# A change to a kernel

A Trainium2 kernel in raw Bass. Each change is traced through the code before it is run; then its result is given, and at the end why.

## The inputs

From the reference program:

~~~python
D_MODEL = 1024
BATCH = 1
SEQ = 1024
DEPTH = 2
DEC_BATCH = 8
DEC_SEQ = 8
PAST_LEN = 1024
PAGE_SIZE = 128
N_EVEN = (DEPTH + 1) // 2
N_ODD = DEPTH // 2
H_A = 8
HD_A = 64
W_A = H_A * HD_A
H_B = 8
BW_B = 64
W_B = H_B * BW_B
CONV_B = 4
C_LRU = 8.0
H_C = 8
CW_C = 128
W_C = H_C * CW_C
CHUNK = 128
D_FF = 3 * D_MODEL
CONV_F = 3
Q_BLOCK = 128
EPS = 1e-6
D_IN_EVEN = 3 * W_A + 2 * W_B
kernel_name = "stickbreak_rglru_chunkmlp_convffn_step"
~~~

The reference program's inputs, by name, type and shape:

~~~text
x_prompt: float32 [1, 1024, 1024]
x_sample: float32 [8, 8, 1024]
cache_k: float32 [1, 80, 128, 8, 64]
cache_v: float32 [1, 80, 128, 8, 64]
state_lru_h: float32 [1, 8, 512]
state_lru_conv: float32 [1, 8, 3, 512]
state_ffn_conv: float32 [2, 8, 2, 3072]
page_table: int32 [8, 8]
g_mix: float32 [2, 1024]
g_ffn: float32 [2, 1024]
w_in_even: float32 [1, 1024, 2560]
g_q: float32 [1, 64]
g_k: float32 [1, 64]
sb_bias: float32 [1, 8]
w_conv_lru: float32 [1, 4, 512]
b_conv_lru: float32 [1, 512]
w_rgate: float32 [1, 8, 64, 64]
b_rgate: float32 [1, 8, 64]
w_igate: float32 [1, 8, 64, 64]
b_igate: float32 [1, 8, 64]
lru_lambda: float32 [1, 8, 64]
w_out_even: float32 [1, 1024, 1024]
w_in_odd: float32 [1, 1024, 2048]
g_v: float32 [1, 1024]
w_spatial: float32 [1, 8, 128, 128]
b_spatial: float32 [1, 8, 128]
w_out_odd: float32 [1, 1024, 1024]
w_gate: float32 [2, 1024, 3072]
w_up: float32 [2, 1024, 3072]
w_ffn_conv: float32 [2, 3, 3072]
b_ffn_conv: float32 [2, 3072]
w_down: float32 [2, 3072, 1024]
~~~

## The kernel

This version passes the check below. Parts that the changes do not touch are left out, as marked.

~~~python
from contextlib import ExitStack
import concourse.bass as bass
from concourse import mybir
F32 = mybir.dt.float32
F32R = mybir.dt.float32r
BF16 = mybir.dt.bfloat16
ACT = mybir.ActivationFunctionType
ALU = mybir.AluOpType
P = 128
D = 1024
KT = D // P
SEQ = 1024
NSEQ, SLEN = 8, 8
NS = NSEQ * SLEN
CH = 364
T = 3 * CH
USED = SEQ + NS
# ... lines 18 to 20 left out
FT = FF // P
# ... lines 22 to 42 left out
class Weights:
    def __init__(self, nc, ctx):
        self.raw = ctx.enter_context(nc.sbuf_tensor("w_raw", [P, 2, D], F32))
        self.hi = ctx.enter_context(nc.sbuf_tensor("w_hi_part", [P, 2, D], F32R))
        self.lo = ctx.enter_context(nc.sbuf_tensor("w_lo_part", [P, 2, D], F32R))
# ... lines 48 to 71 left out
    def split_lo(self, pool, n, par, hi=None, dst=None):
# ... lines 73 to 82 left out
def chunk(c):
    return slice(c * CH, min((c + 1) * CH, USED))
def halves(tile):
    return tile.rearrange("p (h n) -> p h n", h=2)
def width(c):
    return chunk(c).stop - chunk(c).start
def dense(pe, bank, pairs, x_ready=None, freed=None):
    last = len(pairs) - 1
    mm = None
# ... lines 92 to 101 left out
class Core:
    def __init__(self, nc, ctx, dram):
        self.nc, self.dram = nc, dram
        def sb(name, shape, dt=F32):
            return ctx.enter_context(nc.sbuf_tensor(name, shape, dt))
        self.x = sb("x_residual", [P, KT, T])
        self.rb = sb("rms_scale", [P, T])
        self.ident = sb("identity", [P, P])
        self.ones = sb("all_ones", [P, P])
        self.par = sb("params", [P, 76])
        self.w = Weights(nc, ctx)
        self.ps = ctx.enter_context(nc.psum_tensor("psum_all", [P, 8, 512], F32))
# ... lines 114 to 116 left out
    def even_constants(self, ctx):
        def sb(name, shape, dt=F32):
            return ctx.enter_context(self.nc.sbuf_tensor(name, shape, dt))
# ... lines 120 to 144 left out
        self.core, self.xs, self.prow, self.crow, self.hrow, self.sm = core, xs, prow, crow, hrow, sm
# ... lines 146 to 185 left out
        core, w, const_ready, masks_ready = self.core, self.core.w, self.const_ready, self.masks_ready
# ... lines 187 to 211 left out
        core, xs = self.core, self.xs
# ... lines 213 to 231 left out
        core = self.core
# ... lines 233 to 265 left out
        core = self.core
# ... lines 267 to 280 left out
        core, sm, exp_ready = self.core, self.sm, self.exp_ready
# ... lines 282 to 312 left out
class Norm:
    def __init__(self, core, ctx, tag, act_hi, act_lo, sums, squares, gain):
        self.core, self.hi, self.lo, self.sums, self.sq, self.gain = core, act_hi, act_lo, sums, squares, gain
        def sem(name):
            return core.sem(name + tag)
        self.s_hi, self.s_lo, self.s_sq = sem("xn_hi"), sem("xn_lo"), sem("squares")
        self.s_sum, self.s_mm, self.s_root, self.s_rb = sem("sq_sums"), sem("sum_mm"), sem("roots"), sem("rb_ready")
# ... lines 320 to 324 left out
    def squares_act(self, act):
        for k in range(KT):
            if k >= 3:
                act.wait_ge(self.s_sum, k - 2)
            dst = self.sums[:, :] if k == 0 else self.sq[k % 2]
            act.activation(dst, self.core.x[:, k, :], ACT.Square).then_inc(self.s_sq, 1)
    def split_dve(self, dve):
        for k in range(KT):
            dve.wait_ge(self.s_hi, k + 1)
            dve.scalar_tensor_tensor(self.lo[:, k, :], self.core.x[:, k, :], self.gain(k),
                                     self.hi[:, k, :].bitcast(F32), ALU.mult, ALU.subtract).then_inc(self.s_lo, 1)
    def sums_dve(self, dve):
        for k in range(1, KT):
            dve.wait_ge(self.s_sq, k + 1)
            if k > 1:
                dve.wait_ge(self.s_sum, k - 1)
            dve.tensor_tensor(self.sums[:, :], self.sums[:, :], self.sq[k % 2], ALU.add).then_inc(self.s_sum, 1)
    def sums_pe(self, pe):
        pe.wait_ge(self.s_sum, KT - 1)
        for c in range(3):
            if c == 2:
                pe.wait_ge(self.s_root, 1)
            pe.matmul(self.core.ps[:, 6 + c % 2, 0:CH], self.core.ones[:, :], self.sums[:, c * CH:(c + 1) * CH],
                      start=True, stop=True).then_inc(self.s_mm, 1)
    def roots_act(self, act, first):
        act.preload_act_table_set("natural_log_exp_and_others")
        first(act)
        for c in range(3):
            act.wait_ge(self.s_mm, c + 1)
            act.activation(self.core.rb[:, c * CH:(c + 1) * CH], self.core.ps[:, 6 + c % 2, 0:CH], ACT.Ln,
                           scale=1.0 / D, bias=EPS).then_inc(self.s_root, 1)
        act.wait_ge(self.s_root, 3)
        act.activation(self.core.rb[:, :], self.core.rb[:, :], ACT.Exp, scale=-0.5).then_inc(self.s_rb, 1)
    def scale_dve(self, dve):
        dve.wait_ge(self.s_rb, 1)
# ... lines 360 to 382 left out
        for kind, which in items:
# ... lines 384 to 430 left out
def slot_order(step, slot, units):
# ... lines 432 to 434 left out
    turned = [("T", u - 1, 0), ("T", u - 1, 1)] if u > 0 else []
# ... lines 436 to 443 left out
        self.bank, self.before, self.at, self.emptied, self.edges = {}, {}, {}, {}, []
# ... lines 445 to 496 left out
def phase_even(core, mix, k_sample, spill):
    core.phase = "_even"
    nc, dr, w = core.nc, core.dram, core.w
    units = attention_units()
    banks = BankTable(units)
    NU, PER = len(units), len(SIDE)
    KEYS, NEW = PAGES * PAGE, PAGES * PAGE + SLEN
    with ExitStack() as ctx:
        def sb(name, shape, dt=F32):
            return ctx.enter_context(nc.sbuf_tensor(name, shape, dt))
# ... lines 507 to 544 left out
        with ExitStack() as rows:
            def row_buffer(name, shape):
                return rows.enter_context(nc.sbuf_tensor(name, shape, F32))
# ... lines 548 to 591 left out
        def wait_filled(eng, key):
            eng.wait_ge(filled, banks.at[key])
# ... lines 594 to 728 left out
        def _(pe):
            def free(key):
                if banks.before[key]:
                    wait_emptied(pe, banks.before[key])
# ... lines 733 to 784 left out
            def logits(u):
                pair, qb, lo, n, diagonal, _, _ = units[u]
                if u % PER == 0:
                    pe.wait_ge(normed, 2 * pair + 2)
                for h in range(2):
# ... lines 790 to 792 left out
                    mm = pe.matmul(bank(key, 0, n), mix[b:b + HD, pair, qb * P:(qb + 1) * P],
                                   kt[pair % 2][b:b + HD, lo:lo + n], start=True, stop=not diagonal,
                                   skip_group_check=True)
                    if not diagonal:
                        mm.then_inc(filled, 1)
                if diagonal:
                    for h in range(2):
                        pe.matmul(bank(("L", u, h), n - P, n), core.ident16[:, :], core.unseen[:, :], start=False,
                                  stop=True, skip_group_check=True).then_inc(filled, 1)
            def weights(u):
                n = units[u][3]
                for h in range(2):
# ... lines 805 to 807 left out
                    if not units[u][4]:
                        pe.wait_ge(edged, banks.edges[u] - 1 + h)
# ... lines 810 to 814 left out
            def values(u):
                pair, qb, lo, n, _, opens, closes = units[u]
# ... lines 817 to 847 left out
            def cached_logits(s):
# ... lines 849 to 852 left out
                for h in range(2) if s < NSEQ - 1 else (1, 0):
# ... lines 854 to 857 left out
                    for c in range(4):
                        mm = pe.matmul(core.ps[32 * c:32 * c + 32, 3 + h, :], qd[:, c, s, :],
                                       ktr[:, c, h * 512:(h + 1) * 512], start=a == 0, stop=a == 1,
                                       skip_group_check=True)
                mm.then_inc(qk_done, 1)
            def new_logits():
# ... lines 864 to 869 left out
                for s in range(NSEQ):
                    for c in range(4):
                        mm = pe.matmul(core.ps[32 * c:32 * c + 32, 7, (s // 2) * 8:(s // 2) * 8 + 8], qd[:, c, s, :],
                                       k_sample[:, c, SLEN * s:SLEN * (s + 1)], start=False, stop=s == NSEQ - 1,
                                       skip_group_check=True)
# ... lines 875 to 976 left out
        def _(act):
# ... lines 978 to 983 left out
            def sigmoids(u, by_head):
# ... lines 985 to 987 left out
                if u >= 2:
                    wait_filled(act, ("T", u - 2, 1))
                    act.wait_ge(scanned, 2 * u)
                    if not units[u - 1][4]:
                        act.wait_ge(edged, banks.edges[u - 1])
# ... lines 993 to 1072 left out
            def side(key):
# ... lines 1074 to 1092 left out
                elif kind in ("qs", "ks"):
# ... lines 1094 to 1097 left out
                    act.activation(nb[:, a:b], lane(key), ACT.Ln, scale=1.0 / HD, bias=EPS).then_inc(read_act, 1)
# ... lines 1099 to 1179 left out
        def _(dve):
# ... lines 1181 to 1213 left out
            def evacuate(key):
# ... lines 1215 to 1226 left out
                dve.tensor_tensor(dst, lane(key), core.rb[:, a:b], ALU.mult).then_inc(read_dve, 1)
# ... lines 1228 to 1414 left out
class Squares:
    def __init__(self, core, tag, sq, banks):
        self.core, self.sq, self.sum_banks = core, sq, banks
        def sem(name):
            return core.sem(name + tag)
        self.s_sq, self.s_sum, self.s_mm, self.s_root, self.s_rb = (
            sem(n) for n in ("squares", "sq_sums", "sum_mm", "roots", "rb_ready"))
    def square(self, act, m):
        if m >= 2:
            act.wait_ge(self.s_sum, m - 1)
        act.activation(halves(self.core.rb[:, 0:USED]) if m == 0 else self.square_at(m),
# ... lines 1426 to 1431 stand in the diff
        pool.wait_ge(self.s_sq, m + 1)
        if m > 1:
            pool.wait_ge(self.s_sum, m - 1)
        total = halves(self.core.rb[:, 0:USED])
        pool.tensor_tensor(total, total, self.square_at(m), ALU.add).then_inc(self.s_sum, 1)
    def sums_pe(self, pe, which):
        for c in which:
            pe.wait_ge(self.s_sum, KT - 1)
            if c == 2:
                pe.wait_ge(self.s_root, 1)
            pe.matmul(self.core.ps[:, self.sum_banks + c % 2, 0:width(c)], self.core.ones[:, :], self.core.rb[:, chunk(c)],
                      start=True, stop=True).then_inc(self.s_mm, 1)
    def roots_act(self, act, which=(0, 1, 2)):
        if 0 in which:
# ... lines 1446 to 1452 stand in the diff
        act.wait_ge(self.s_root, 3)
        act.activation(self.core.rb[:, 0:USED], self.core.rb[:, 0:USED], ACT.Exp, scale=-0.5).then_inc(self.s_rb, 1)
    def scale_dve(self, dve):
        dve.wait_ge(self.s_rb, 1)
class Lead(Squares):
    def __init__(self, core, tag, operand, sq, gain, ffn):
        super().__init__(core, tag, sq, 6)
        self.hi, self.lo, self.gain, self.ffn = operand[:, :, 0, :], operand[:, :, 1, :], gain, ffn
        self.s_hi, self.s_lo = core.sem("xn_hi" + tag), core.sem("xn_lo" + tag)
    def tile_act(self, act, m):
        act.wait_ge(*self.ffn.residual_done(m))
        if m == 0:
            act.wait_ge(*self.ffn.x_lo_done(3, 6))
        elif m >= 3:
            act.wait_ge(self.ffn.product, self.ffn.done(JOBS - 1, 0 if m == 3 else 1))
        act.activation(self.hi[:, m, :], self.core.x[:, m, 0:USED], ACT.Copy, scale=self.gain(m)).then_inc(self.s_hi, 1)
        self.square(act, m)
    def tile_dve(self, dve, m):
        dve.wait_ge(self.s_hi, m + 1)
        dve.scalar_tensor_tensor(self.lo[:, m, :], self.core.x[:, m, 0:USED], self.gain(m),
                                 self.hi[:, m, :].bitcast(F32), ALU.mult, ALU.subtract).then_inc(self.s_lo, 1)
    def operand_ready(self, pe, k):
        pe.wait_ge(self.s_lo, k + 1)
class FfnParams:
    def __init__(self, core, layer, scratch, par, state, rows_free):
        self.core, self.layer, self.par, self.state, self.rows_free = core, layer, par, state, rows_free
# ... lines 1479 to 1492 left out
    def turn(self, pe):
        ps, ident = self.core.ps, self.core.ident
# ... lines 1495 to 1499 left out
        ps = self.core.ps
# ... lines 1501 to 1504 left out
class Output:
    def __init__(self, core, tag, src, operand, weight, ffn, params, flip):
        self.core, self.src, self.hi, self.lo = core, src, operand[:, :, 0, :], operand[:, :, 1, :]
        self.weight, self.ffn, self.params, self.flip = weight, ffn, params, flip
# ... lines 1509 to 1516 left out
    def job_done(self, m):
        return self.core.w.used, self.n0 + m + 3 - self.skew
    def sync(self, sp):
        w, n0 = self.core.w, self.n0
        for m in range(2, KT):
# ... lines 1522 to 1531 stand in the diff
            self.ffn.add_squares(pool, m)
    def tensor(self, pe, banks_free=None):
        w, n0 = self.core.w, self.n0
        def step(k):
            pe.wait_ge(self.lo_ready, k + 1)
        for m in range(KT):
# ... lines 1538 to 1543 left out
            dense(pe, self.bank(m), [(w.hi[:, par, k * P:(k + 1) * P], w.lo[:, par, k * P:(k + 1) * P],
# ... lines 1545 to 1548 left out
    def split_act(self, act, k):
        act.activation(self.hi[:, k, :], self.src[:, k, 0:USED], ACT.Copy).then_inc(self.hi_ready, 1)
# ... lines 1551 to 1561 left out
    def vector(self, dve):
        for m in range(KT):
# ... lines 1564 to 1568 left out
            dve.tensor_tensor(tile, tile, self.bank(m)[:, :, 0:CH], ALU.add).then_inc(self.evac, 1)
# ... lines 1570 to 1573 left out
HALF = USED // 2
HB = HALF // 2
PAIRS = FT // 2
JOBS1 = 2 * PAIRS
ROUNDS, QUARTERS = 4, 4
JOBS2 = ROUNDS * QUARTERS
JOBS = JOBS1 + JOBS2
B21, B11, T1, T2, B22, NT4, T3 = range(7)
SPILL_AT = (1, 0, 3, 4, 2, 5, 6)
class Ffn(Squares):
# ... lines 1584 to 1588 left out
    def __init__(self, core, layer, mem, buf, params, banks, hidden, spill):
        tag = f"_ffn{layer}"
        super().__init__(core, tag, mem.sq, banks["d"])
        self.core, self.layer, self.mem, self.buf, self.params = core, layer, mem, buf, params
        self.banks, self.hidden, self.spill = banks, hidden, spill
        dr = core.dram
        self.w_gate, self.w_up, self.w_down = dr["w_gate"][layer], dr["w_up"][layer], dr["w_down"][layer]
        (self.product, self.act_out, self.dve_out, self.w_hi, self.w_lo, self.b_hi, self.b_lo) = (
            core.sem(n + tag) for n in ("product", "act_out", "dve_out", "block_w_hi", "block_w_lo", "b_hi", "b_lo"))
# ... lines 1598 to 1604 left out
        (self.x_hi, self.x_lo, self.rows_tr, self.rows_copied, self.stored) = (
            core.sem(n + tag) for n in ("piece_hi", "piece_lo", "rows_tr", "rows_copied", "stored"))
# ... lines 1607 to 1616 left out
        self.raw_even = core.w.raw[:, :, :].rearrange("p s m -> p (s m)")
        self.out = None
    @staticmethod
    def done(n, i):
        return 7 * n + (Ffn.OPENING.index(i) if n == 0 else i) + 1
    def x_out(self, eng, q):
# ... lines 1623 to 1628 stand in the diff
    def residual_done(self, m):
        return self.dve_out, self.residual_count(m)
    def x_lo_done(self, r, i):
        return self.x_lo, 7 * r + i + 1
    def gain(self, m):
        return self.core.g_ffn(self.layer, m)
    @staticmethod
    def depth(n):
        return 4 if n < JOBS1 else 3
    def raw(self, n):
        cols = 512 * self.depth(n)
# ... lines 1640 to 1646 stand in the diff
        return 8 * n + self.SUM_ORDER[which]
    def lo_ready(self, n, i):
        if i in (0, 1, 5):
            return self.w_lo, 3 * n + (0, 1, 5).index(i) + 1
        return self.w_dve, 8 * n + self.SUM_LO_ORDER[i]
    def sums(self, n, which):
        return self.core.ps[:, 6 if which in ("S1", "S4") else 7, 0:P * self.depth(n)].rearrange("p (q c) -> p q c", c=P)
# ... lines 1654 to 1688 left out
    def raw_free(self, eng, n):
        eng.wait_ge(*self.lo_ready(n, 5))
        eng.wait_ge(self.w_dve, self.sum_count(n, "S3"))
# ... lines 1692 to 1694 left out
    def spill_tile(self, sp, m):
        sp.wait_ge(self.out.evac, m + 1)
        sp.dma_start(self.spill[:, m, :], self.core.x[:, m, :]).then_inc(self.x_moved[m // 2], 16)
# ... lines 1698 to 1727 left out
    def sync(self, sp):
        self.x_out(sp, 1)
        sp.wait_ge(self.sum_lead, self.T_MADE[NT4][1])
# ... lines 1731 to 1751 left out
        sp.wait_ge(*self.x_lo_done(0, B21))
# ... lines 1753 to 1757 left out
        sp.wait_ge(self.hc, 16 * PAIRS)
        self.reload(sp, 2)
        sp.wait_ge(self.hu0, 16 * PAIRS)
        sp.wait_ge(self.hu1, 16 * PAIRS)
# ... lines 1762 to 1782 left out
    def block_sum(self, dve, n, which):
        done = self.sum_count(n, which)
        if which == "S1":
            dve.wait_ge(self.w_in[n % 2], 16 * (n // 2 + 1))
            if n:
                dve.wait_ge(*self.lo_ready(n - 1, 4))
            else:
                dve.wait_ge(self.params.copied, 2)
            x, y, op = self.part(n, 0, 1), self.part(n, 1, 1), ALU.add
        elif which == "S2":
            dve.wait_ge(self.w_dve, done - 1)
            x, y, op = self.sums(n, "S1"), self.part(n, 0, 0), ALU.subtract
        elif which == "S4":
            dve.wait_ge(*self.lo_ready(n, 2))
            x, y, op = self.part(n, 1, 0), self.sums(n, "S2"), ALU.subtract
        else:
            dve.wait_ge(*self.lo_ready(n, 3))
            x, y, op = self.part(n, 0, 0), self.part(n, 0, 1), ALU.subtract
        dve.tensor_tensor(self.sums(n, which), x, y, op).then_inc(self.w_dve, 1)
    def block_lo(self, eng, n, i):
        eng.wait_ge(self.w_hi, 7 * n + i + 1)
        eng.tensor_tensor(self.block(n, i, 1).rearrange("p (q c) -> p q c", c=P), self.source(n, i),
                          self.block(n, i, 0).bitcast(F32).rearrange("p (q c) -> p q c", c=P), ALU.subtract
                          ).then_inc(self.lo_ready(n, i)[0], 1)
    def gate_scale(self, pool, t, r):
        pool.wait_ge(self.gelu_ready, 2 * t + r + 1)
        pool.tensor_tensor(self.conv[:, r, :], self.conv[:, r, :], self.core.rb[:, 0:USED], ALU.mult
                           ).then_inc(self.gr_ready, 1)
    def piece_lo(self, eng, r, i):
        eng.wait_ge(self.x_hi, 7 * r + i + 1)
        eng.tensor_tensor(self.operand(JOBS1, i, 1), self.piece(7 * r + i),
                          self.operand(JOBS1, i, 0).bitcast(F32), ALU.subtract
                          ).then_inc(self.x_lo, 1)
    def gpsimd(self, pool, behind=None):
        self.block_lo(pool, 0, 0)
        self.block_lo(pool, 0, 1)
        self.add_squares(pool, KT - 2)
        self.block_lo(pool, 0, 5)
        for n in range(JOBS):
            t = n // 2
            up, last = n < JOBS1 and n % 2, n == JOBS - 1
# ... lines 1824 to 1840 stand in the diff
                behind(n - (JOBS - QUARTERS))
    def multiply(self, pe, n, i, x_low=None):
        name, first = self.GROUPS[i]
        b = self.banks[name]
        depth = self.depth(n)
# ... lines 1846 to 1848 left out
        mm = None
# ... lines 1850 to 1857 left out
    def opening(self, pe):
# ... lines 1859 to 1867 left out
        made_first(T1)
        pe.wait_ge(self.b_lo, 11)
        pe.wait_ge(*self.lo_ready(0, 0))
        self.multiply(pe, 0, 0)
        pe.wait_ge(self.b_lo, 12)
# ... lines 1873 to 1882 stand in the diff
        self.opening(pe)
        for n in range(1, JOBS):
            m = n - JOBS1
            dve = 3 * n if n < JOBS1 else 3 * JOBS1 + 7 * m
            for i in range(7):
                pe.wait_ge(*self.lo_ready(n, i))
                if n < JOBS1:
                    if i == 0:
                        pe.wait_ge(self.act_out, 4 * n)
                    elif i == 1:
                        pe.wait_ge(self.dve_out, dve)
                    elif i == 3:
                        pe.wait_ge(self.dve_out, dve + 1)
                    elif i == 4:
                        pe.wait_ge(self.act_out, 4 * n + 2)
                    elif i == 6:
                        pe.wait_ge(self.act_out, 4 * n + 3)
                else:
                    if i == 0 and m == 0:
                        pe.wait_ge(self.act_out, 4 * JOBS1)
                    elif i in (0, 1):
                        pe.wait_ge(self.dve_out, dve - 1 + i)
                    elif i in (3, 4, 6):
# ... lines 1906 to 1923 stand in the diff
                if behind and m >= JOBS2 - QUARTERS:
                    behind(m - (JOBS2 - QUARTERS), i)
    def turn_state_rows(self, pe):
        pe.wait_ge(self.gc_ready, FT)
        for g in range(6):
            mm = pe.transpose(self.core.ps[0:72, self.banks["d"] + g // 4, (g % 4) * P:(g % 4 + 1) * P],
                              self.mem.pk[:, 4 * g:4 * g + 4, :].rearrange("p q c -> p (q c)"), self.core.ident[:, :])
        mm.then_inc(self.rows_tr, 1)
    def state_rows_act(self, act):
        act.wait_ge(self.rows_tr, 1)
        for a, n in ((0, 4), (4, 2)):
            act.copy(self.rows[:, a:a + n, :], self.core.ps[0:72, self.banks["d"] + a // 4, 0:n * P]
                     .rearrange("p (g c) -> p g c", c=P)).then_inc(self.rows_copied, 1)
    def block_hi(self, act, n, i):
# ... lines 1938 to 1940 left out
        if i not in (0, 1, 5):
            act.wait_ge(self.w_dve, self.sum_count(n, ("", "", "S2", "S4", "S4", "", "S3")[i]))
        act.activation(self.block(n, i, 0).rearrange("p (q c) -> p q c", c=P), self.source(n, i), ACT.Copy
                       ).then_inc(self.w_hi, 1)
    def copy_out(self, act, n, i):
        t = n // 2
        r, h, name = {0: (0, 0, "d"), 2: (1, 1, "bb"), 3: (0, 1, "a"), 5: (1, 0, "d")}[i]
        act.wait_ge(self.product, self.done(n, i))
        if t:
            if n % 2 == 0:
                act.wait_ge(self.gc_ready, 2 * t - 1 + r)
            else:
                act.wait_ge(self.hsum, 4 * t)
                act.wait_ge(self.hu1 if r else self.hu0, 16 * t)
        elif n == 0:
            self.x_out(act, 0)
            act.wait_ge(self.sum_lead, self.T_MADE[NT4][0])
        else:
            self.x_out(act, 3)
            act.wait_ge(self.b_lo, 12)
            act.wait_ge(self.sum_lead, self.T_MADE[NT4][3])
        act.copy(self.half(self.target(n, r), h).rearrange("p (h n) -> p h n", h=2), self.group(name)
                 ).then_inc(self.act_out, 1)
# ... lines 1964 to 1972 left out
    def conv_first(self, act, t, r):
        f, par = 2 * t + r, self.params.par
        gb, gc, xs = self.g[:, r, :], self.conv[:, r, :], self.mem.xs[:, r]
        act.wait_ge(self.g_ready, f + 1)
        if t:
            act.wait_ge(self.hc, 16 * t)
        else:
            self.x_out(act, 2)
        act.activation(gc, gb[:, 2:2 + USED], ACT.Identity, scale=par[:, f + 2 * FT:f + 2 * FT + 1],
                       bias=par[:, f + 3 * FT:f + 3 * FT + 1]).then_inc(self.conv_act, 1)
        act.copy(self.mem.pk[:, f, 0:2], gb[:, SEQ:SEQ + 2])
        act.copy(self.mem.pk[:, f, 2:18].rearrange("p (s j) -> p s j", j=2),
                 gb[:, 2 + SEQ:2 + USED].rearrange("p (s t) -> p s t", t=SLEN)[:, :, SLEN - 2:SLEN])
        act.copy(xs[:, :, 0:2], self.params.state[:, f, :].rearrange("p (s j) -> p s j", j=2))
        act.copy(xs[:, :, 2:2 + SLEN], gb[:, 2 + SEQ:2 + USED].rearrange("p (s t) -> p s t", t=SLEN)
                 ).then_inc(self.conv_act, 1)
    def gelu(self, act, t, r):
        act.wait_ge(self.gc_ready, 2 * t + r + 1)
        act.activation(self.conv[:, r, :], self.conv[:, r, :], ACT.Gelu_apprx_tanh).then_inc(self.gelu_ready, 1)
# ... lines 1992 to 2005 left out
    def opening_act(self, act):
# ... lines 2007 to 2013 left out
        act.wait_ge(self.s_sum, KT - 3)
        self.block_hi(act, 0, 4)
        act.wait_ge(self.out.freed, 2)
        self.even_copy(act, T3, 0, 1)
        self.even_copy(act, T3, 1, 1)
        self.sum_hi(act, T1)
        self.even_copy(act, T3, 2, 1)
        self.even_copy(act, T3, 3, 1)
        self.square(act, KT - 2)
        act.wait_ge(*self.out.job_done(KT - 1))
        self.block_hi(act, 0, 5)
        self.tile_hi(act, KT - 1)
# ... lines 2026 to 2050 stand in the diff
            t, m = n // 2, n - JOBS1
            r, p = m // QUARTERS, m % QUARTERS
            for i in range(7):
                if n < JOBS1 and i in (0, 2, 3, 5):
                    self.copy_out(act, n, i)
                if (n, i) == (JOBS1, 0):
# ... lines 2057 to 2072 stand in the diff
                    for k in self.FIRST_PIECES.get((n - JOBS1, i), ()):
                        self.piece_hi(act, 0, k)
                elif n >= JOBS1 and p == QUARTERS - 1 and r < ROUNDS - 1:
                    self.piece_hi(act, r + 1, i)
                if (n, i) == (JOBS1 - 1, 5):
                    self.gelu(act, t, 1)
                if m == 1 and i == 3:
                    self.state_rows_act(act)
                if behind and n >= JOBS - QUARTERS:
                    behind(n - (JOBS - QUARTERS), i)
    def tile_dve(self, dve, m):
        for which, (i, h) in enumerate(((B21, 0), (B22, 1)) if m % 2 else ((B11, 0),)):
# ... lines 2085 to 2090 left out
    def t3_sum(self, dve, q):
        dve.wait_ge(self.act_lead, self.T3_COPIED[q])
        dve.scalar_tensor_tensor(self.temp(T3)[:, q], self.half(self.core.x[:, 2 * q + 1, :], 1), self.gain(2 * q + 1),
                                 self.temp(T3)[:, q], ALU.mult, ALU.subtract).then_inc(self.sum_lead, 1)
    def t2_sum(self, dve, q):
        dve.wait_ge(self.out.freed, 3)
        dve.wait_ge(self.sum_lead, self.T_MADE[T3][q])
        dve.scalar_tensor_tensor(self.temp(T2)[:, q], self.half(self.core.x[:, 2 * q, :], 0), self.gain(2 * q),
                                 self.temp(T3)[:, q], ALU.mult, ALU.add).then_inc(self.sum_lead, 1)
    def t1_sum(self, dve, q):
        dve.wait_ge(self.act_lead, self.T1_COPIED[q])
        dve.scalar_tensor_tensor(self.temp(T1)[:, q], self.half(self.core.x[:, 2 * q, :], 1), self.gain(2 * q),
                                 self.temp(T1)[:, q], ALU.mult, ALU.subtract).then_inc(self.sum_lead, 1)
    def nt4_sum(self, dve, q):
        dve.wait_ge(self.sum_lead, self.T_MADE[T2][q])
# ... lines 2106 to 2108 left out
    def sum_lo(self, dve, i):
        dve.wait_ge(self.act_lead, self.T_HI[i])
        if i != T1:
            dve.wait_ge(self.sum_lead, self.T_MADE[NT4][3])
# ... lines 2113 to 2127 left out
    def opening_dve(self, dve):
# ... lines 2129 to 2132 left out
        self.tile_lo(dve, KT - 1, 1, B22, 1)
# ... lines 2134 to 2136 left out
            self.nt4_sum(dve, q)
        self.add_out(dve, 0, 1)
        self.sum_lo(dve, T2)
        self.sum_lo(dve, NT4)
        self.block_lo(dve, 0, 6)
        self.add_out(dve, 0, 4)
# ... lines 2143 to 2176 stand in the diff
        if i == 6:
            dst = self.target(n, 1).rearrange("p (c h n) -> p c h n", c=2, h=2)
            src = self.group("a").unsqueeze(1).to_broadcast((P, 2, 2, HB))
        else:
            dst = self.half(self.target(n, 0), i == 4).rearrange("p (h n) -> p h n", h=2)
            src = self.group("a" if i == 1 else "bb")
        dve.tensor_tensor(dst, dst, src, ALU.add).then_inc(self.dve_out, 1)
    def scale_gate(self, dve, t, r):
        dve.wait_ge(self.dve_out, 6 * t + 2 + r)
        g = self.g[:, r, 2:2 + USED]
        dve.tensor_tensor(g, g, self.core.rb[:, 0:USED], ALU.mult).then_inc(self.g_ready, 1)
    def conv_tap(self, dve, o, t, r, j):
        f, par = 2 * t + r, self.params.par
        gb, gc = self.g[:, r, :], self.conv[:, r, :]
        if j:
            dve.wait_ge(self.conv_act, 2 * f + 1)
        else:
            o.after()
        o.did(dve.scalar_tensor_tensor(gc, gb[:, j:j + USED], par[:, f + FT * j:f + FT * j + 1], gc, ALU.mult, ALU.add))
    def conv_samples(self, dve, o, t, r):
        f, par, xs = 2 * t + r, self.params.par, self.mem.xs[:, r]
        def tap(j):
            return par[:, f + FT * j:f + FT * j + 1]
        gcs = self.conv[:, r, SEQ:USED].rearrange("p (s t) -> p s t", t=SLEN)
        dve.wait_ge(self.conv_act, 2 * f + 2)
        o.after()
        o.did(dve.tensor_scalar(gcs, xs[:, :, 2:2 + SLEN], tap(2), tap(3), ALU.mult, ALU.add))
        o.after()
        o.did(dve.scalar_tensor_tensor(gcs, xs[:, :, 1:1 + SLEN], tap(1), gcs, ALU.mult, ALU.add))
        o.after()
        dve.scalar_tensor_tensor(gcs, xs[:, :, 0:SLEN], tap(0), gcs, ALU.mult, ALU.add).then_inc(self.gc_ready, 1)
    def hidden_tile(self, dve, t, r):
        dve.wait_ge(self.gr_ready, 2 * t + r + 1)
        dve.wait_ge(self.dve_out, 3 * (2 * t + 1) + 2 + r)
        dve.tensor_tensor(self.u[:, r, :], self.u[:, r, :], self.conv[:, r, :], ALU.mult).then_inc(self.hid, 1)
    def hidden_sum(self, eng, t, i):
        b11, b12, b21, b22 = (self.half(self.u[:, r, :], h) for r in range(2) for h in range(2))
        t1, t2, nt4, t3 = (self.half(self.conv[:, r, :], h) for r in range(2) for h in range(2))
        dst, x, y, op, count = {T1: (t1, b12, b11, ALU.subtract, 0), T3: (t3, b22, b12, ALU.subtract, 1),
                                T2: (t2, t3, b11, ALU.add, 2), NT4: (nt4, b21, t2, ALU.subtract, 3)}[i]
        eng.wait_ge(self.hid, 2 * t + (1 if i == T1 else 2))
        eng.wait_ge(self.hsum, 4 * t + count)
        eng.tensor_tensor(dst, x, y, op).then_inc(self.hsum, 1)
    def add_residual(self, dve, n, i):
        m = n - JOBS1
        base, p = 3 * JOBS1 + 7 * m, m % QUARTERS
        top, low = self.core.x[:, 2 * p, :], self.core.x[:, 2 * p + 1, :]
        if m < QUARTERS and i == 0:
            dve.wait_ge(self.x_moved[p], 64)
        dve.wait_ge(self.product, self.done(n, i))
        if i in (1, 4, 6):
            dve.wait_ge(self.dve_out, base + {1: 1, 4: 4, 6: 6}[i])
        if i == 6:
            dst = low[:, 0:USED].rearrange("p (c h n) -> p c h n", c=2, h=2)
            src = self.group("a").unsqueeze(1).to_broadcast((P, 2, 2, HB))
        else:
            tile, h = ((top, 0), (top, 0), (low, 1), (top, 1), (top, 1), (low, 0))[i]
            dst = self.half(tile, h).rearrange("p (h n) -> p h n", h=2)
            src = self.group(self.GROUPS[i][0])
        dve.tensor_tensor(dst, dst, src, ALU.add).then_inc(self.dve_out, 1)
    def vector(self, dve, behind):
        o = Order(dve, self.dve_step)
# ... lines 2239 to 2263 stand in the diff
            self.conv_tap(dve, o, t, 0, 1)
            self.add_out(dve, u, 1)
            self.conv_tap(dve, o, t, 0, 0)
            self.conv_samples(dve, o, t, 0)
            self.block_lo(dve, u + 1, 2)
            self.block_sum(dve, u + 1, "S4")
            self.conv_tap(dve, o, t, 1, 1)
            self.block_lo(dve, u + 1, 3)
            self.block_sum(dve, u + 1, "S3")
            self.conv_tap(dve, o, t, 1, 0)
            self.conv_samples(dve, o, t, 1)
            self.add_out(dve, u, 4)
            self.block_lo(dve, u + 1, 4)
            if last:
                self.piece_lo(dve, 0, B21)
                self.piece_lo(dve, 0, B11)
            else:
                self.hidden_tile(dve, t, 0)
# ... lines 2282 to 2315 stand in the diff
            self.block_sum(dve, n, "S2")
    def next_lo(self, dve, n, i):
        if n < JOBS and i in (2, 3, 4, 6):
# ... lines 2319 to 2348 stand in the diff
        self.turned, self.act_copied, self.dve_copied, self.s_turned, self.s_copied, self.s_stored = (
            core.sem(n + "_rows") for n in ("turned", "act_copied", "dve_copied", "s_turned", "s_copied", "s_stored"))
        self.stored = [core.sem(f"stored{k}_rows") for k in range(3)]
    def tensor(self, pe, m):
        pe.wait_ge(*self.ffn.residual_done(m))
        if m < KT - 2:
            n = JOBS - QUARTERS + 1 + m // 2
            pe.wait_ge(self.ffn.dve_out, 3 * JOBS1 + 7 * (n - JOBS1) + (5 if m % 2 else 1))
        elif m == KT - 2:
            pe.wait_ge(self.ffn.dve_out, self.ffn.residual_count(KT - 1) - 1)
        for t in range(8):
            mm = pe.transpose(self.core.ps[:, self.bank(m) + t // 4, (t % 4) * P:(t % 4 + 1) * P],
                              self.core.x[:, m, t * P:(t + 1) * P], self.core.ident[:, :])
            if t % 4 == 3:
                mm.then_inc(self.turned, 1)
# ... lines 2364 to 2374 left out
    def scalar(self, act, m):
        if m == 0:
            act.wait_ge(*self.ffn.x_lo_done(3, 6))
        self.buffer_free(act, m)
        act.wait_ge(self.turned, 2 * m + 1)
# ... lines 2380 to 2386 left out
    def vector(self, dve, m):
        if m == 0:
            dve.wait_ge(*self.ffn.x_lo_done(3, 6))
        self.buffer_free(dve, m)
        dve.wait_ge(self.turned, 2 * m + 2)
# ... lines 2392 to 2411 left out
class Odd:
    def __init__(self, core, operand, buf, ffn, lead):
        self.core, self.hi, self.lo = core, operand[:, :, 0, :], operand[:, :, 1, :]
        self.buf, self.ffn, self.lead = buf, ffn, lead
# ... lines 2416 to 2432 left out
    def sync(self, sp, next_slabs):
# ... lines 2434 to 2444 left out
        sp.wait_ge(self.ffn.product, 7 * JOBS)
# ... lines 2446 to 2464 left out
    def first_hi(self, act, par):
        w, ffn = self.core.w, self.ffn
        free = (ffn.product, ffn.done(JOBS - 1, 5)) if par else (ffn.stored, 16 * 8)
        w.split_hi(act, self.n0 + par, self.n0 // 2, par, free)
    def first_lo(self, pool, par):
        if par:
            pool.wait_ge(self.ffn.product, 7 * JOBS)
# ... lines 2472 to 2501 left out
    def first(self, pe):
        w = self.core.w
        w.wait_ready(pe, self.n0)
        pe.wait_ge(self.ffn.dve_out, self.ffn.residual_count(KT - 1) - 1)
# ... lines 2506 to 2516 left out
    def prepare(self, pe):
        b, ident = self.buf, self.core.ident
        pe.wait_ge(self.w_in, 16 * 9)
        pe.wait_ge(self.ffn.rows_copied, 2)
        pe.wait_ge(*self.ffn.residual_done(KT - 1))
# ... lines 2522 to 2582 left out
    def scalar(self, act, out):
        w, n0, b, ps = self.core.w, self.n0, self.buf, self.core.ps
# ... lines 2585 to 2602 left out
        def scale(h):
            act.wait_ge(self.summed, h + 1)
            act.activation(b.ss[:, :], b.ss[:, :], ACT.Ln, scale=1.0 / P, bias=EPS).then_inc(self.logged, 1)
# ... lines 2606 to 2641 left out
    def vector(self, dve, out):
        b, ps, rb = self.buf, self.core.ps, self.core.rb
# ... lines 2644 to 2715 left out
def phase_rest(core, mix, spill, hidden):
    core.phase = ""
# ... lines 2718 to 2720 left out
    ring, area, misc, behind = 57184, 81760, 81760 + 121856, 81760 + 124416
# ... lines 2722 to 2885 left out
        core = Core(nc, ctx, dram)
# ... lines 2887 to 2924 left out
~~~

## The check

Each version is built for the chip and then run in the instruction-level simulator with its race detector on. The run must end, and the outputs must be finite and agree with the reference within bounds. A version can fail by a data race, a semaphore race, a deadlock, NaN or inf, wrong values, a read of memory that it has not written, or a refusal by the build. The simulator fills memory that was never written with NaN and refuses most reads of bytes that still belong to an earlier tile. The race detector takes semaphore waits and drains, with what follows from them, as order. Queue order serves between TensorE's matmuls and transposes, except in the row-tile case below; on another engine it does not order a compute instruction's write after an earlier compute instruction's read, whatever the distance. It also counts as data races, when nothing orders them, two engines on one PSUM bank and 32-partition quadrant, reads included; two matmuls from different row tiles of one tiling mode into one bank and quadrant; and two Pool instructions in which different Q7 cores both read or both write the same 16 partitions, the cores being counted from each operand's start partition. A wait on an engine's compute instruction covers its earlier compute instructions. Most reads of SBUF or PSUM bytes last written under another tensor's name are refused, padding included.

## Change 1, to the kernel above

~~~diff
--- before.py
+++ after.py
@@ -1426,6 +1426,8 @@
                        halves(self.core.x[:, m, 0:USED]), ACT.Square).then_inc(self.s_sq, 1)
     def square_at(self, m):
         return halves(self.sq[:, 0:USED])
+    def sum_bank(self, c):
+        return self.sum_banks + c % 2
     def add_squares(self, pool, m):
         if m == 0:
             return
@@ -1446,7 +1448,7 @@
             act.preload_act_table_set("natural_log_exp_and_others")
         for c in which:
             act.wait_ge(self.s_mm, c + 1)
-            act.activation(self.core.rb[:, chunk(c)], self.core.ps[:, self.sum_banks + c % 2, 0:width(c)], ACT.Ln,
+            act.activation(self.core.rb[:, chunk(c)], self.core.ps[:, self.sum_bank(c), 0:width(c)], ACT.Ln,
                            scale=1.0 / D, bias=EPS).then_inc(self.s_root, 1)
         if 2 not in which:
             return
@@ -1522,10 +1524,12 @@
             w.load(sp, n0 + m, m % 2, square_slab(self.weight, m * P))
             if m >= 4:
                 self.ffn.spill_tile(sp, m - 4)
+        self.ffn.spill_tile(sp, 4)
+        self.ffn.spill_tile(sp, 5)
         sp.wait_ge(w.s_lo, n0 + KT + 2)
         self.ffn.load(sp, 0)
-        for m in range(4, KT):
-            self.ffn.spill_tile(sp, m)
+        self.ffn.spill_tile(sp, 6)
+        self.ffn.spill_tile(sp, 7)
     def gpsimd(self, pool):
         for m in range(KT - 2):
             self.core.w.split_lo(pool, self.n0 + m + 2, m % 2)
@@ -1623,6 +1627,23 @@
         eng.wait_ge(self.x_moved[q], 32)
     def square_at(self, m):
         return self.mem.late_sq if m >= KT - 2 else super().square_at(m)
+    def sum_bank(self, c):
+        return self.banks["bb"] if c == 2 else self.banks["d"] + c
+    def sums_pe(self, pe, which):
+        late = self.square_at(KT - 1)
+        pe.wait_ge(self.s_sum, KT - 2)
+        pe.wait_ge(self.s_sq, KT)
+        for c in which:
+            out = self.core.ps[:, self.sum_bank(c), 0:width(c)]
+            pe.matmul(out, self.core.ones[:, :], self.core.rb[:, chunk(c)], start=True, stop=False,
+                      skip_group_check=True)
+            a, b = c * CH, c * CH + width(c)
+            for h in range(2):
+                lo, hi = max(a, HALF * h), min(b, HALF * (h + 1))
+                if lo < hi:
+                    mm = pe.matmul(out[:, lo - a:hi - a], self.core.ones[:, :], late[:, h, lo - HALF * h:hi - HALF * h],
+                                   start=False, stop=True, skip_group_check=True)
+            mm.then_inc(self.s_mm, 1)
     @staticmethod
     def residual_count(m):
         return 3 * JOBS1 + 7 * (QUARTERS * (ROUNDS - 1) + m // 2) + (7 if m % 2 else 5)
@@ -1640,7 +1661,7 @@
         if n % 2 == 0:
             return self.raw_even[:, 0:cols]
         return (self.raw_odd1 if n < JOBS1 else self.buf.raw_odd2)[:, 0:cols]
-    FIRST_PIECES = {(-1, 4): (B21, B11), (-1, 5): (T1,), (-1, 6): (T2,), (0, 1): (NT4,), (0, 2): (T3,)}
+    FIRST_PIECES = {(-1, 4): (B21, B11), (-1, 5): (T1,), (-1, 6): (T2,), (0, 1): (NT4, T3)}
     SUM_ORDER = {"S1": 1, "S2": 2, "S4": 4, "S3": 6}
     SUM_LO_ORDER = {2: 3, 3: 5, 4: 7, 6: 8}
     def sum_count(self, n, which):
@@ -1824,17 +1845,14 @@
             for i in range(7):
                 if not last and i in (0, 1, 5):
                     self.block_lo(pool, n + 1, i)
-                if n == 0 and i == 1:
-                    self.add_squares(pool, KT - 1)
-                if up and n > 1 and (i == 3 or i == 5 and n < JOBS1 - 1):
+                if up and n < JOBS1 - 1 and i in (3, 5):
                     self.gate_scale(pool, t, (i - 3) // 2)
-                elif n == JOBS1 and i == 1:
+                elif n == JOBS1 and i == 5:
+                    self.gate_scale(pool, PAIRS - 1, 0)
                     self.gate_scale(pool, PAIRS - 1, 1)
-                elif n == 2 and i in (0, 1):
-                    self.gate_scale(pool, 0, i)
-                if up and i == 6 and 1 < n < JOBS1 - 1 or n == 2 and i == 1:
-                    self.hidden_sum(pool, (n - 1) // 2, T1)
-                if n and n % 2 == 0 and n < JOBS1 and i == (1 if n == 2 else 0):
+                if up and i == 6 and n < JOBS1 - 1:
+                    self.hidden_sum(pool, t, T1)
+                if n and n % 2 == 0 and n < JOBS1 and i == 0:
                     for k in (T3, T2, NT4):
                         self.hidden_sum(pool, t - 1, k)
             if behind and n >= JOBS - QUARTERS:
@@ -1873,10 +1891,14 @@
         pe.wait_ge(*self.lo_ready(0, 4))
         pe.wait_ge(self.act_out, 1)
         self.multiply(pe, 0, 4)
+        pe.wait_ge(self.act_out, 2)
+        self.sums_pe(pe, (0, 1))
         pe.wait_ge(self.dve_out, 1)
         made_first(T2)
-        pe.wait_ge(self.act_out, 2)
+        pe.wait_ge(self.s_root, 2)
         made_first(NT4)
+        pe.wait_ge(self.dve_out, 2)
+        self.sums_pe(pe, (2,))
         pe.wait_ge(self.act_out, 3)
         made_first(T3)
     def tensor(self, pe, before=None, behind=None):
@@ -1906,18 +1928,13 @@
                         pe.wait_ge(self.dve_out, dve + (0, 0, 0, 2, 3, 0, 4)[i])
                     if m % QUARTERS == 0:
                         pe.wait_ge(*self.x_lo_done(m // QUARTERS, i))
-                if n == 1 and i == 5:
+                if n == 1 and i == 2:
                     pe.wait_ge(self.s_root, 3)
                 if m == 1 and i == 5:
                     pe.wait_ge(self.rows_copied, 2)
                 if before and m >= JOBS2 - QUARTERS:
                     before(m - (JOBS2 - QUARTERS), i)
                 self.multiply(pe, n, i)
-                if n == 1 and i == 1:
-                    pe.wait_ge(self.act_out, 5)
-                    self.sums_pe(pe, (0, 1))
-                elif n == 1 and i == 3:
-                    self.sums_pe(pe, (2,))
                 if m == 1 and i == 3:
                     pe.wait_ge(self.dve_out, dve + 1)
                     self.turn_state_rows(pe)
@@ -2026,25 +2043,18 @@
         self.block_hi(act, 0, 6)
         self.square(act, KT - 1)
         self.copy_out(act, 0, 2)
+        self.copy_out(act, 0, 0)
         self.sum_hi(act, T2)
-        self.copy_out(act, 0, 0)
         self.sum_hi(act, NT4)
+        self.roots_act(act, (0, 1))
         self.sum_hi(act, T3)
+        self.copy_out(act, 0, 3)
         self.block_hi(act, 1, 0)
         self.block_hi(act, 1, 1)
-        self.copy_out(act, 0, 3)
         self.copy_out(act, 0, 5)
+        self.roots_act(act, (2,))
         for i in range(2, 7):
             self.block_hi(act, 1, i)
-    def first_conv_act(self, act, i):
-        if i == 1:
-            self.roots_act(act, (0, 1))
-        elif i == 3:
-            self.roots_act(act, (2,))
-            self.conv_first(act, 0, 0)
-            self.conv_first(act, 0, 1)
-        elif i == 6:
-            self.gelu(act, 0, 0)
     def scalar(self, act, behind=None):
         self.opening_act(act)
         for n in range(1, JOBS):
@@ -2057,16 +2067,12 @@
                     self.piece_hi(act, 0, B22)
                 if n < JOBS - 1:
                     self.block_hi(act, n + 1, i)
-                if n == 1:
-                    self.first_conv_act(act, i)
-                if n < JOBS1 and t and n % 2 == 0 and i == 5:
+                if n < JOBS1 and (n, i) in ((1, 0), (2 * t, 5)):
                     self.conv_first(act, t, 0)
-                if n < JOBS1 and t and n % 2 and i == 1:
+                if n < JOBS1 and n % 2 and i == 1:
                     self.conv_first(act, t, 1)
-                if n < JOBS1 - 1 and t and n % 2 and i in (3, 5):
+                if n < JOBS1 - 1 and n % 2 and i in (3, 5):
                     self.gelu(act, t, (i - 3) // 2)
-                elif (n, i) == (2, 0):
-                    self.gelu(act, 0, 1)
                 elif n == JOBS1 - 1 and i == 3:
                     self.gelu(act, t, 0)
                 if n in (JOBS1 - 1, JOBS1):
@@ -2143,34 +2149,11 @@
         self.sum_lo(dve, T3)
         self.block_sum(dve, 1, "S1")
         self.block_sum(dve, 1, "S2")
+        self.add_out(dve, 0, 6)
         self.block_lo(dve, 1, 2)
         self.block_sum(dve, 1, "S4")
-        self.add_out(dve, 0, 6)
         self.block_lo(dve, 1, 3)
         self.block_sum(dve, 1, "S3")
-    def first_pair_dve(self, dve, o):
-        self.block_lo(dve, 1, 4)
-        self.add_out(dve, 1, 1)
-        self.block_lo(dve, 1, 6)
-        self.block_sum(dve, 2, "S1")
-        self.block_sum(dve, 2, "S2")
-        self.block_lo(dve, 2, 2)
-        self.block_sum(dve, 2, "S4")
-        self.block_lo(dve, 2, 3)
-        self.block_sum(dve, 2, "S3")
-        self.scale_dve(dve)
-        self.scale_gate(dve, 0, 0)
-        self.scale_gate(dve, 0, 1)
-        self.conv_tap(dve, o, 0, 0, 1)
-        self.add_out(dve, 1, 4)
-        self.conv_tap(dve, o, 0, 0, 0)
-        self.conv_samples(dve, o, 0, 0)
-        self.block_lo(dve, 2, 4)
-        self.conv_tap(dve, o, 0, 1, 1)
-        self.conv_tap(dve, o, 0, 1, 0)
-        self.conv_samples(dve, o, 0, 1)
-        self.add_out(dve, 1, 6)
-        self.block_lo(dve, 2, 6)
     def add_out(self, dve, n, i):
         dve.wait_ge(self.product, self.done(n, i))
         dve.wait_ge(self.act_out, 4 * n + {1: 1 if n else 2, 4: 3, 6: 4}[i])
@@ -2239,25 +2222,28 @@
         self.opening_dve(dve)
         self.x_out(dve, 0)
         o.did(dve.memset(self.g[:, :, 0:2], 0.0))
+        self.scale_dve(dve)
         dve.wait_ge(self.params.copied, 2)
-        self.first_pair_dve(dve, o)
-        for t in range(1, PAIRS):
+        for t in range(PAIRS):
             g, u, last = 2 * t, 2 * t + 1, t == PAIRS - 1
-            self.block_sum(dve, u, "S1")
-            self.block_sum(dve, u, "S2")
-            if t == 1:
-                self.hidden_tile(dve, 0, 0)
-            self.hidden_tile(dve, t - 1, 1)
-            self.add_out(dve, g, 1)
-            self.block_lo(dve, u, 2)
-            self.block_sum(dve, u, "S4")
-            self.block_lo(dve, u, 3)
-            self.block_sum(dve, u, "S3")
-            self.add_out(dve, g, 4)
-            self.block_lo(dve, u, 4)
-            self.scale_gate(dve, t, 0)
-            self.add_out(dve, g, 6)
-            self.block_lo(dve, u, 6)
+            if t:
+                self.block_sum(dve, u, "S1")
+                self.block_sum(dve, u, "S2")
+                self.hidden_tile(dve, t - 1, 1)
+                self.add_out(dve, g, 1)
+                self.block_lo(dve, u, 2)
+                self.block_sum(dve, u, "S4")
+                self.block_lo(dve, u, 3)
+                self.block_sum(dve, u, "S3")
+                self.add_out(dve, g, 4)
+                self.block_lo(dve, u, 4)
+                self.scale_gate(dve, t, 0)
+                self.add_out(dve, g, 6)
+                self.block_lo(dve, u, 6)
+            else:
+                self.scale_gate(dve, t, 0)
+                self.block_lo(dve, 1, 4)
+                self.block_lo(dve, 1, 6)
             self.block_sum(dve, u + 1, "S1")
             self.block_sum(dve, u + 1, "S2")
             self.scale_gate(dve, t, 1)
@@ -2282,34 +2268,68 @@
             self.add_out(dve, u, 6)
             if not last:
                 self.block_lo(dve, u + 1, 6)
-        self.down_first(dve)
-        for n in range(JOBS1 + 1, JOBS):
+        for n in range(JOBS1, JOBS):
             r, p = (n - JOBS1) // QUARTERS, (n - JOBS1) % QUARTERS
-            turn, turned = p == QUARTERS - 1 and r < ROUNDS - 1, p == 0
-            if not turned:
+            turn, after_turn = p == QUARTERS - 1 and r < ROUNDS - 1, p == 1
+            if p == 0:
+                self.turned_job(dve, n, r)
+            elif turn:
+                self.turn_job(dve, n, r)
+            else:
+                if after_turn:
+                    self.block_lo(dve, n, 4)
+                    self.block_lo(dve, n, 6)
                 self.next_sums(dve, n + 1)
-            for i in range(7):
-                self.add_residual(dve, n, i)
-                if turn and i == 1:
-                    self.piece_lo(dve, r + 1, B21)
-                elif turn and i == 2:
-                    self.piece_lo(dve, r + 1, B11)
-                elif turned and i == 1:
-                    self.piece_lo(dve, r, B22)
-                elif turned and i == 2:
-                    self.piece_lo(dve, r, NT4)
-                    self.next_sums(dve, n + 1)
-                elif turned and i == 3:
-                    self.piece_lo(dve, r, T3)
-                self.next_lo(dve, n + 1, i - (1 if turned else 0))
-                if turn and i == 5:
-                    self.piece_lo(dve, r + 1, T1)
-                elif turn and i == 6:
-                    self.piece_lo(dve, r + 1, T2)
-                if turned and i == 6:
-                    self.next_lo(dve, n + 1, 6)
-                if r == ROUNDS - 1:
-                    behind(p, i)
+                for i in range(7):
+                    self.add_residual(dve, n, i)
+                    if n == JOBS1 + 1:
+                        self.last_hidden(dve, i)
+                    self.next_lo(dve, n + 1, i)
+                    if r == ROUNDS - 1:
+                        behind(p, i)
+    def turn_job(self, dve, n, r):
+        self.next_sums(dve, n + 1)
+        self.add_residual(dve, n, 0)
+        self.add_residual(dve, n, 1)
+        self.piece_lo(dve, r + 1, B21)
+        self.add_residual(dve, n, 2)
+        self.piece_lo(dve, r + 1, B11)
+        self.next_lo(dve, n + 1, 2)
+        self.add_residual(dve, n, 3)
+        self.next_lo(dve, n + 1, 3)
+        self.add_residual(dve, n, 4)
+        self.next_lo(dve, n + 1, 4)
+        self.add_residual(dve, n, 5)
+        self.piece_lo(dve, r + 1, T1)
+        self.add_residual(dve, n, 6)
+        self.piece_lo(dve, r + 1, T2)
+    def turned_job(self, dve, n, r):
+        if r == 0:
+            self.piece_lo(dve, 0, T1)
+        self.add_residual(dve, n, 0)
+        if r == 0:
+            self.piece_lo(dve, 0, T2)
+        self.block_lo(dve, n, 6)
+        self.add_residual(dve, n, 1)
+        self.piece_lo(dve, r, B22)
+        self.add_residual(dve, n, 2)
+        self.piece_lo(dve, r, NT4)
+        self.add_residual(dve, n, 3)
+        self.piece_lo(dve, r, T3)
+        self.block_sum(dve, n + 1, "S1")
+        self.add_residual(dve, n, 4)
+        self.block_sum(dve, n + 1, "S2")
+        self.add_residual(dve, n, 5)
+        self.next_lo(dve, n + 1, 2)
+        self.add_residual(dve, n, 6)
+        self.next_lo(dve, n + 1, 3)
+    def last_hidden(self, dve, i):
+        t = PAIRS - 1
+        if i < 2:
+            self.hidden_tile(dve, t, i)
+        elif i < 4:
+            for k in ((T1, T3), (T2, NT4))[i - 2]:
+                self.hidden_sum(dve, t, k)
     def next_sums(self, dve, n):
         if n < JOBS:
             self.block_sum(dve, n, "S1")
@@ -2319,30 +2339,6 @@
             self.block_lo(dve, n, i)
             if i in (2, 3):
                 self.block_sum(dve, n, ("S4", "S3")[i - 2])
-    def down_first(self, dve):
-        n, t = JOBS1, PAIRS - 1
-        self.piece_lo(dve, 0, T1)
-        self.block_lo(dve, n, 6)
-        self.add_residual(dve, n, 0)
-        self.piece_lo(dve, 0, T2)
-        self.add_residual(dve, n, 1)
-        self.next_sums(dve, n + 1)
-        self.piece_lo(dve, 0, B22)
-        self.add_residual(dve, n, 2)
-        self.next_lo(dve, n + 1, 2)
-        self.piece_lo(dve, 0, NT4)
-        self.add_residual(dve, n, 3)
-        self.next_lo(dve, n + 1, 3)
-        self.piece_lo(dve, 0, T3)
-        self.add_residual(dve, n, 4)
-        self.add_residual(dve, n, 5)
-        self.next_lo(dve, n + 1, 4)
-        self.add_residual(dve, n, 6)
-        self.next_lo(dve, n + 1, 6)
-        self.hidden_tile(dve, t, 0)
-        self.hidden_tile(dve, t, 1)
-        for i in (T1, T3, T2, NT4):
-            self.hidden_sum(dve, t, i)
 class Rows:
     def __init__(self, core, ffn, ys, ysample):
         self.core, self.ffn, self.ys, self.ysample = core, ffn, ys, ysample
~~~

### Trace

1. Inventory, in diff order.
 - `sum_bank` in `Squares`, and `roots_act` through it: PSUM bank choice only.
 - `Output.sync`: spills 4 and 5 go before `load(sp, 0)`.
 - `Ffn.sum_bank` and `Ffn.sums_pe`: banks d, d+1, bb; reads `rb` and `late_sq`; semaphores `s_sum`, `s_sq`, `s_mm`.
 - `FIRST_PIECES`: T3 at (0, 1).
 - `gpsimd`: `add_squares(KT-1)` removed; gate and hidden moves.
 - `opening`, `tensor`: sums moved into job 0; `s_root` waits.
 - `opening_act`, `scalar`: roots, `conv_first` and `gelu` earlier.
 - DVE: pair 0 joins the loop; `turn_job`, `turned_job`, `last_hidden` replace `down_first`.

2. Spills. `spill_tile(sp, 5)` waits `out.evac` 6. All eight slab loads are issued in the loop above, so output tile 5 needs nothing from `load(sp, 0)` on the printed lines. The count on each `x_moved[q]` stays 2 × 16 = 32.

3. Sum of squares. `add_squares` now runs for m = 1..6, giving `s_sum` = 6 = `KT - 2`, the value awaited. Square 7 waits `s_sum` 6, so Pool has finished with square 6 in `late_sq` before it is overwritten; `s_sq` 8 covers square 7.
 Ranges: c=0 is columns 0:364 with late half 0, 0:364. c=1 is 364:728, split at 544 into out 0:180 (half 0, 364:544) and 180:364 (half 1, 0:184). c=2 is 728:1088, half 1, 184:544. Every column gets both terms once. By the Trainium skill's PSUM page the start matmul clears the bank and sets its columns, and the later partial matmuls add. Widths of 364 and 360 fit a 512-column bank.

4. Could another line still wait for `s_sum` 7? Printed: `opening_act` waits `KT - 3`; the base `sums_pe` is overridden. Several Ffn lines are left out and show nothing either way.

5. PSUM banks in the opening. Group names from `copy_out`, `add_out`: 0 d, 1 a, 2 bb, 3 a, 4 bb, 5 d, 6 a. `act_out` counts: copy (0,2) = 1, (0,0) = 2, (0,3) = 3, (0,5) = 4.
 - Sums 0 and 1 take d, d+1 after `act_out` 2, so product 0 has been read.
 - NT4 (d) waits `s_root` 2, so both Ln reads are complete.
 - Sum 2 takes bb after `dve_out` 2, that is `add_out(0, 4)`; copy (0,2) is older.
 - T3 (a) waits `act_out` 3.
 - Product (1,2), into bb, waits `s_root` 3.
 No two engines meet in a bank.

6. Does the opening cycle? PE sums 0, 1 need copy (0,0), which needs product 0 and the NT4 temp also awaited by copy (0,2). ACT `roots_act(act, (0, 1))` follows `sum_hi` T2, NT4, so PE's T2 can complete. `add_out(0, 4)` needs `act_out` 3, copy (0,3), which needs product T2, issued by PE before NT4 and sum 2. T3 needs `sum_lo(T3)`, after `add_out(0, 4)` on DVE. ACT reaches copy (0,5) after NT4, then `roots_act(act, (2,))`. No cycle.

7. `rb`: Ln writes chunk c after `s_mm` c+1; sum 2 reads chunk 2 only, after chunks 0 and 1 have changed. Exp waits `s_root` 3, DVE waits `s_rb`.
 `late_sq`'s backing is left out. Its last read moves to PE, before `s_mm` 3.

8. Pair 0. DVE has done `add_out(0, 6)`, so `scale_gate(0, 1)`'s `dve_out` 3 is met. ACT at (1,0): copy, `block_hi(2, 0)`, `conv_first(0, 0)` on `g_ready` 1, already issued. At (1,1) `conv_first(0, 1)` needs `g_ready` 2, set after S1 and S2 of block 2, which need `lo_ready(1, 4)`, now done before.
 `gelu(0, 0)` at (1,3) needs `gc_ready` 1 after taps; `add_out(1, 1)` ahead of the second tap needs `act_out` 5, copy (1,0). `hidden_tile(0, 0)` needs `gr_ready` 1: Pool at (1,3), and `dve_out` 5, `add_out(1, 4)`. `block_lo(2, 4)` needs ACT at (1,4), which follows gelu. No cycle. The memset columns reach the taps through `g_ready` and `conv_act`.

9. `conv_first` trips: `((1, 0), (2 * t, 5))` gives (1,0), (2,5), ..., (22,5); the odd-job condition gives r=1. `conv_act` keeps order. `gr_ready` stays in order: (0,0), (0,1), ..., with both of pair 11 at job 24, i=5.

10. `w_dve` order must be S1, S2, lo2, S4, lo3, S3, lo4, lo6. Block 24: up to lo4 in the pair loop, lo6 in `turned_job`. Block 25: S1 to S3 in `turned_job`, then lo4, lo6 under `after_turn`. Block 28: S1 to lo4 in `turn_job`, lo6 in `turned_job`. Counts agree. lo6 precedes product 6, behind only product 0. S1's wait on lo4 and S2's wait on S1 order the PSUM rewrites, lo6 standing before S1 on DVE.

11. Pieces: `x_lo` order is 0..6 in each round. In `turned_job` product (n,4) needs B22, issued after residual 1; product 5 needs NT4, after residual 2; product 6 needs T3, after residual 3. All precede the residual that waits. `x_hi` order NT4, T3 is kept by `FIRST_PIECES`.

12. The last hidden tiles move from job 24 to job 25, after `next_sums(dve, 26)` and `add_residual(25, 0)`. Does SP hold block 26's load, or the reload of x quarter 1, behind `sp.wait_ge(self.hc, 16 * PAIRS)`? That would hang. The printed line after that wait is `self.reload(sp, 2)`, suggesting quarters 0 and 1 went earlier; quarter 2 is needed only at job 26, after the hidden sums. The load's position is left out, so nothing printed shows a cycle.

13. `turned_job` drops `behind(0, i)` in round 3. `behind`'s body is left out. Printed lines fit no work at p=0: `Rows.tensor` waits in job 1 + m // 2 of the last round. ACT and PE still call theirs. This remains open, without a shown fault.

14. Forecast: a pass. The riskiest new access is sum 2 into bb, closed by `pe.wait_ge(self.dve_out, 2)` before it and `s_root` 3 at product (1,2). The residual risk is a hang through the unseen SP order or the dropped `behind` calls.

Verdict before the run: it passes the check (chance of passing: 66 in 100).

### Result

The version passed the check. It also gave the right result on a Trainium2 chip.

## Why change 1 passed

A near version deadlocked:

~~~text
DeadlockException: Deadlock detected!
simulate(): machine quiescent with 54 timeline(s) still parked — deadlock:
  core 0 I-14992: parked on SemWait { wait: SyncWait { sync_type: semaphore, id: 136, ant_name: Some("piece_lo_ffn0"), wait_mode: sem_ge_imm, wait_value: Some(7), wait_reg: None }, receive_overhead_ns: 29 }
  core 0 I-
~~~

From that version to this one:

~~~diff
--- before.py
+++ after.py
@@ -1662,5 +1662,5 @@
             return self.raw_even[:, 0:cols]
         return (self.raw_odd1 if n < JOBS1 else self.buf.raw_odd2)[:, 0:cols]
-    FIRST_PIECES = {(-1, 4): (B21, B11), (-1, 5): (T1,), (-1, 6): (T2,), (0, 1): (NT4,), (0, 2): (T3,)}
+    FIRST_PIECES = {(-1, 4): (B21, B11), (-1, 5): (T1,), (-1, 6): (T2,), (0, 1): (NT4, T3)}
     SUM_ORDER = {"S1": 1, "S2": 2, "S4": 4, "S3": 6}
     SUM_LO_ORDER = {2: 3, 3: 5, 4: 7, 6: 8}
~~~

The easiest break is in round 0 of the down phase, between ACT and DVE. In `turned_job`, `self.piece_lo(dve, r, T3)` stands before `self.block_sum(dve, n + 1, "S1")` and `"S2"`. `piece_lo` waits `x_hi` 7, which ACT's T3 `piece_hi` supplies.

At job 24 ACT runs `block_hi(act, n + 1, i)` before the `FIRST_PIECES` lookup. For i = 2, `block_hi` waits for S2 of block 25. With T3 under `(0, 2)`, ACT waits for S2 before issuing T3, while DVE waits for T3 before S1 and S2: a cycle.

Under `(0, 1): (NT4, T3)`, of block 25 only `block_hi(25, 0)` and `block_hi(25, 1)` stand ahead. Indices 0 and 1 are in `(0, 1, 5)`, so both skip the `w_dve` wait, and T3 is issued before S2 is awaited.

The near version's `piece_lo_ffn0` wait for 7 is `x_lo_done(0, T3)`, 7 · 0 + 6 + 1. The parked instruction is likely PE's, before product (24, 6). The two versions differ only in this entry.

The earlier kernel kept `(0, 2)` safely because `down_first` ran `self.next_sums(dve, n + 1)` ahead of the B22, NT4 and T3 pieces. The rule comes from the code: a wait must not stand ahead of the increment that its own fulfilment needs.

The trace in hindsight. Step 11 came closest to deciding it: it checked the `x_lo` order and named `FIRST_PIECES`, but stopped at "x_hi order NT4, T3 is kept". It did not test ACT's `block_hi(25, i)` waits against `turned_job`, so the pass was reached without closing the real risk. One count is false: step 2 says that all eight slab loads are issued in the loop above, but `for m in range(2, KT)` issues six, for slabs 2 to 7. Its conclusion stands, since slab 5 is among them. Step 14 ranked sum 2 into bank bb as the riskiest access; the near run shows the fragile place was the T3 entry. Steps 12 and 13 rested on left-out lines: the SP load order, and the bodies called through `behind`. The pass settles both for this run: no hang and no wrong output. The left-out lines in step 4 likewise hid no fatal wait on `s_sum` 7.

To carry over. When a change reorders one engine's work around a cross-engine handoff, check on the partner engine which waits stand ahead of the handoff's increment, and whether any of them needs work that the reorder has now put after it.
